# A change to a kernel

A Trainium2 kernel in raw Bass. Each change is traced through the code before it is run; then its result is given, and at the end why.

## The inputs

From the reference program:

~~~python
D_MODEL = 1024
BATCH = 1
SEQ = 512
DEPTH = 1
GRID_W = 64
CTX_LEN = 256
D_HYENA = 512
HYENA_ORDER = 2
FILTER_EMB = 33
FILTER_WIDTH = 64
FILTER_TARGET = 1e-2
FAST_DECAY_PCT = 0.3
SLOW_DECAY_PCT = 1.5
N_HEADS = 4
HEAD_DIM = 64
D_ATTN = N_HEADS * 2 * HEAD_DIM
ROPE_BASE = 10000.0
Q_BLOCK = 128
D_FF = ((8 * D_MODEL + 3 * 256 - 1) // (3 * 256)) * 256
EPS = 1e-6
OFF_Q = (HYENA_ORDER + 1) * D_HYENA
OFF_K = OFF_Q + D_ATTN
OFF_V = OFF_K + D_ATTN
OFF_G = OFF_V + D_ATTN
N_COLS = OFF_G + 2 * D_MODEL
DEPTH_2 = 2
N_MIXERS = 2
CHUNK = 128
GMLP_WIDTH = 2 * D_MODEL
GMLP_GROUPS = 8
GMLP_GROUP_DIM = GMLP_WIDTH // GMLP_GROUPS
FOX_HEAD_DIM = 64
FOX_HEADS = D_MODEL // FOX_HEAD_DIM
FOX_WIDTH = FOX_HEADS * FOX_HEAD_DIM
D_FF_2 = 4 * D_MODEL
N_GMLP = (DEPTH_2 + 1) // 2
N_FOX = DEPTH_2 // 2
RMS_EPS = 1e-6
LN_EPS = 1e-5
_drawn_inputs = setup_inputs
def setup_inputs(seed=0):
    out = dict(first_inputs(seed))
    for name, value in second_inputs(seed + 1).items():
        if name != "x":
            out[name + "_2"] = value
    return out
def setup_inputs(seed=0):
    import zlib
    import numpy as np
    out = dict(_drawn_inputs(seed))
    spreads = {}
    factors = {'g_mix_post': 2.955,
     'g_ffn_post': 3.081,
     'hy_conv_b': 8.0,
     'hy_f_b1': 3.416,
     'hy_f_b2': 2.826,
     'hy_f_freq': 8.0,
     'lambda_q1': 8.0,
     'lambda_k1': 8.0,
     'lambda_q2': 3.493,
     'att_subln_g': 4.174,
     'gmlp_ln_g_2': 7.426,
     'gmlp_ln_b_2': 7.322,
     'fox_q_g_2': 8.0,
     'fox_k_g_2': 8.0,
     'mix_norm_g_2': 3.221}
    for name, (base, spread) in spreads.items():
        noise = np.random.default_rng([zlib.crc32(name.encode()), seed]).standard_normal(out[name].shape)
        drawn = base * np.exp(spread * noise) if base else spread * noise
        out[name] = __import__('jax').numpy.asarray(drawn.astype(out[name].dtype))
    for name, factor in factors.items():
        out[name] = (out[name] * factor).astype(out[name].dtype)
    return out
~~~

## The kernel

This version passes the check below. Parts that the changes do not touch are left out, as marked.

~~~python
import math
from contextlib import ExitStack
import concourse.bass as bass
from concourse import mybir
F32 = mybir.dt.float32
F32R = mybir.dt.float32r
ALU = mybir.AluOpType
ACT = mybir.ActivationFunctionType
AX = mybir.AxisListType
P = 128
D = 1024
KD = D // P
L = 512
NT = L // P
CTX = 256
NKEY = L + CTX
KT = NKEY // P
HEADS = 4
HY = 512
HC = HY // P
FF = 2816
FC = FF // P
EPS = 1e-6
LN_EPS = 1e-5
LAM_INIT = 0.2
MAGIC = 12582912.0
RING = 4
ADA_T = 48
PHASES = [("hyena", 12, 12), ("qkv", 12, 12), ("mix", 24, 32), ("wout", 8, 8), ("gateup", 44, 44),
          ("down", 24, 8), ("g_in", 32, 32), ("g_out", 16, 8),
          ("up0a", 16, 16), ("dn0a", 16, 8), ("up0b", 16, 16), ("dn0b", 16, 8),
          ("fox", 32, 32), ("fox_out", 8, 8),
          ("up1a", 16, 16), ("dn1a", 16, 8), ("up1b", 16, 16), ("dn1b", 16, 8)]
TB, CB = {}, {}
_t, _c = 0, RING
for _n, _nt, _nc in PHASES:
    TB[_n], CB[_n] = _t, _c
    _t += _nt
    _c += _nc
TILES = _t
COLS, NCOLS = {}, 0
for _n, _w in [("g_mix_pre", 8), ("g_mix_post", 8), ("g_ffn_pre", 8), ("g_ffn_post", 8), ("b_ada", 96),
               ("conv_w", 36), ("conv_b", 12), ("subln", 1), ("ln_g", 16), ("ln_b", 16),
               ("mixn", 16), ("mlpn", 16), ("q_g", 1), ("k_g", 1), ("b_f", 1), ("c", 16),
               ("lam_q", 2), ("lam_k", 2), ("fb1", 1), ("fb2", 1), ("freq", 1)]:
    COLS[_n] = NCOLS
    NCOLS += _w
NORMS = ["mix_pre", "ctx", "mix_post", "ffn_pre", "ffn_post", "g_mix", "mlp0", "fox", "mlp1"]
def build(nc, a):
    ctx = ExitStack()
    with ctx:
        def sb(name, shape, dt=F32):
            return ctx.enter_context(nc.sbuf_tensor(name, shape, dt))
        def sem(name):
            return ctx.enter_context(nc.semaphore(name))
        def overlay(start, specs):
            with ExitStack() as s:
                if start:
                    s.enter_context(nc.sbuf_tensor(f"gap_{specs[0][0]}", [P, start // 4], F32))
                return [s.enter_context(nc.sbuf_tensor(n, sh, dt)) for n, sh, dt in specs]
        KB = 1024
        raw = [sb(f"w_raw{i}", [P, 8, P]) for i in range(RING)]
        whi = [sb(f"w_hi{i}", [P, 8, P], F32R) for i in range(RING)]
        wlo = [sb(f"w_lo{i}", [P, 8, P], F32R) for i in range(RING)]
        xT = sb("xT", [P, KD, L])
        cols = sb("cols", [P, NCOLS])
        ada = sb("ada", [P, ADA_T * 2])
        csil = sb("csil", [P, 16])
        ones = sb("ones", [P, P])
        ones_d = sb("ones_d", [P, P])
        ones_hd = sb("ones_hd", [P, P])
        blk64 = sb("blk64", [P, P])
        ident = sb("ident", [P, P])
        rot = sb("rot", [P, P])
        cmask = sb("cmask", [P, P])
        acol = sb("acol", [P, 64])
        small = sb("small", [P, 96])
        zcol = sb("zcol", [P, 1])
        epsc = sb("epsc", [P, 2])
        sq = [sb(f"sq{i}", [P, L]) for i in range(2)]
        tmp = [sb(f"tmp{i}", [P, L]) for i in range(2)]
        std = sb("std", [P, L])
        rstd = sb("rstd", [P, L])
        HB = 0
        BIG = 32 * KB
        hh, hl = overlay(HB, [("h_hi", [P, KD, L], F32R), ("h_lo", [P, KD, L], F32R)])
        fE, fO = overlay(HB, [("filt_e", [P, NT, 2 * HY], F32), ("filt_o", [P, NT, 2 * HY], F32)])
        (ff_out,) = overlay(HB, [("ff_out", [P, KD, L], F32)])
        (ghi,) = overlay(HB, [("gate_hi", [P, 16, L], F32R)])
        Gr0, Gs0, Gr1, Gs1 = overlay(BIG, [(n, [P, NT, HY], F32) for n in ("gr0", "gs0", "gr1", "gs1")])
        Gr, Gs = [Gr0, Gr1], [Gs0, Gs1]
        C0, S0, dec, fw3, zT, fw1, fw2, hd, targ, tn, fab = overlay(BIG + 32 * KB, [
            ("c_int", [P, NT, HY], F32), ("s_int", [P, NT, HY], F32), ("decay", [P, 5, HY], F32),
            ("fw3", [65, 2048], F32), ("zT", [33, L], F32), ("fw1", [33, 64], F32), ("fw2", [64, 64], F32),
            ("hd", [65, L], F32), ("targ", [64, L], F32), ("tn", [64, L], F32), ("fab", [P, 2, 2, HY], F32)])
        hb = overlay(BIG + 83 * KB, [("hbias", [1, 2, HY], F32)])[0]
        Cm, Sm, n0, n1, x2T, uT, pad0, pad1 = overlay(BIG + 32 * KB, [
            ("c_half", [P, NT, HY], F32), ("s_half", [P, NT, HY], F32), ("n0", [P, NT, HY], F32),
            ("n1", [P, NT, HY], F32), ("x2T", [P, HC, L], F32), ("uT", [P, 8, L], F32),
            ("pad0", [P, L + 2], F32), ("pad1", [P, L + 2], F32)])
        pads = [pad0, pad1]
        (pw,) = overlay(BIG + 72 * KB, [("pointwise", [P, 2, 4, L], F32)])
# ... lines 103 to 126 left out
        with ExitStack() as s:
            bank = [s.enter_context(nc.psum_tensor(f"bank{i}", [P, L], F32)) for i in range(8)]
        acc, aux = bank[0:4], bank[4:8]
        with ExitStack() as s:
            sc0, sc1, trT = (s.enter_context(nc.psum_tensor(n, [P, 2 * L], F32)) for n in ("scores0", "scores1", "weightsT"))
        scores = [sc0, sc1]
        w_landed = [sem(f"w_landed{i}") for i in range(RING)]
        w_hi, w_lo, w_used, ada_used, c_free = (sem(n) for n in ("w_hi", "w_lo", "w_used", "ada_used", "c_free"))
        d_cols, d_filt, d_dft, d_att, d_x, d_ws, d_wf, d_c, d_out, d_filt2 = (sem(n) for n in (
            "d_cols", "d_filt", "d_dft", "d_att", "d_x", "d_ws", "d_wf", "d_c", "d_out", "d_filt2"))
        consts, c_silu, ada_ready, lam_prod, lam_mm, lam_exp, lam_ready = (sem(n) for n in (
            "consts", "c_silu", "ada_ready", "lam_prod", "lam_mm", "lam_exp", "lam_ready"))
        f_mm, f_arg, f_sin, f_ab, f_eo, g_mm, g_used, f_dve, f_dec = (sem(n) for n in (
            "f_mm", "f_arg", "f_sin", "f_ab", "f_eo", "g_mm", "g_used", "f_dve", "f_dec"))
        nm_sq, nm_sum, nm_std, nm_rstd, nm_tmp, h_hi, h_lo, x_new = (sem(n) for n in (
            "nm_sq", "nm_sum", "nm_std", "nm_rstd", "nm_tmp", "h_hi_s", "h_lo_s", "x_new"))
        acol_ready = sem("acol_ready")
        hy_pad, hy_conv, hy_tr, hy_nat = (sem(n) for n in ("hy_pad", "hy_conv", "hy_tr", "hy_nat"))
# ... lines 145 to 163 left out
        x_sq, x_ss, x_std, x_qk, x_vt, x_vtr, x_vn, x_gt, x_s, x_mk, x_mx, x_p, x_rc, x_rd, x_pn, x_pt, x_pe, x_o, x_og, x_hi, x_lo = (
            sem(n) for n in ("x_sq", "x_ss", "x_std", "x_qk", "x_vt", "x_vtr", "x_vn", "x_gt", "x_s", "x_mk",
                             "x_mx", "x_p", "x_rc", "x_rd", "x_pn", "x_pt", "x_pe", "x_o", "x_og", "x_hi", "x_lo"))
        def col(name, k=0, n=1, rows=P):
            return cols[0:rows, COLS[name] + k:COLS[name] + k + n]
        ACOL = {"mix_pre": 0, "ctx": 8, "mix_post": 16, "ffn_pre": 24, "ffn_post": 32}
        def adac(part, k, which=0):
            m = (part * KD + k) * 2 + which
            return ada[:, m:m + 1]
# ... lines 173 to 185 left out
        def fox_steps(engine, step):
            step(0, None, 0)
            step(1, 0, 1)
            with engine.Fori(0, 3) as j:
                step(j * 2 + 2, j * 2 + 1, 0)
                step(j * 2 + 3, j * 2 + 2, 1)
            step(None, 7, 0)
        PRE = [n for n in NORMS if n not in ("mix_post", "ffn_post")]
        POST = ["mix_post", "ffn_post"]
        TAIL = "dn1b"
        block = ctx.enter_context(nc.Block())
        @block.sync
        def _(sp):
            sp.dma_start(cols[:], a["cols"]).then_inc(d_cols, 16)
            sp.dma_start(zT[:], a["zT"]).then_inc(d_filt, 16)
            sp.dma_start(fw1[:], a["fw1"]).then_inc(d_filt, 16)
            sp.dma_start(fw2[:], a["fw2"]).then_inc(d_filt, 16)
            sp.dma_start(fw3[:], a["fw3"]).then_inc(d_filt2, 16)
            sp.dma_start(dec[:], a["decay"]).then_inc(d_filt2, 16)
            sp.dma_start(hb[:], a["hbias"]).then_inc(d_filt2, 16)
            sp.dma_start(C0[:], a["dft"][0]).then_inc(d_filt2, 16)
            sp.dma_start(S0[:], a["dft"][1]).then_inc(d_filt2, 16)
            for s in range(RING):
                sp.dma_start(raw[s][:], a["w"][s:s + 1].rearrange("o p k n -> p (o k) n")).then_inc(w_landed[s], 16)
            with sp.Fori(1, ADA_T // RING) as i:
                for s in range(RING):
                    sp.wait_ge(ada_used, i * RING + (s - RING + 1))
                    sp.dma_start(raw[s][:], a["w"][bass.ds(i * RING + s, 1)].rearrange("o p k n -> p (o k) n")).then_inc(w_landed[s], 16)
            for s in range(RING):
                sp.wait_ge(ada_used, ADA_T - RING + s + 1)
                sp.dma_start(raw[s][:], a["w"][ADA_T + s:ADA_T + s + 1].rearrange("o p k n -> p (o k) n")).then_inc(w_landed[s], 16)
            with sp.Fori(1, TILES // RING) as i:
                for s in range(RING):
                    sp.wait_ge(w_lo, i * RING + (s - RING + 1))
                    sp.dma_start(raw[s][:], a["w"][bass.ds(i * RING + (s + ADA_T), 1)].rearrange("o p k n -> p (o k) n")).then_inc(w_landed[s], 16)
        @block.gpsimd
        def _(g):
            g.memset(ones[:], 1.0)
            g.memset(ones_d[:], 1.0 / D)
            g.memset(ones_hd[:], 1.0 / P)
            g.memset(zcol[:], 0.0)
            g.memset(epsc[:, 0:1], EPS)
            g.memset(epsc[:, 1:2], LN_EPS)
            g.memset(blk64[:], 0.0).then_inc(consts, 1)
            g.wait_ge(consts, 1)
            g.memset(blk64[0:64, 0:64], 1.0 / 64)
            g.memset(blk64[64:128, 64:128], 1.0 / 64).then_inc(consts, 1)
            with g.Fori(0, TB["g_in"] // RING) as i:
                for s in range(RING):
                    g.wait_ge(w_hi, i * RING + (s + 1))
                    g.tensor_tensor(wlo[s][:], raw[s][:], whi[s][:].bitcast(F32), ALU.subtract).then_inc(w_lo, 1)
            g.wait_ge(d_ws, 32)
            g.affine_select(out=wsT[:], in_=wsT[:], compare_op=ALU.is_ge, fill=0.0, base=0,
                            pattern=[[0, 8], [1, P]], channel_multiplier=-1).then_inc(gws, 1)
            with g.Fori(TB["g_in"] // RING, TILES // RING) as i:
                for s in range(RING):
                    g.wait_ge(w_hi, i * RING + (s + 1))
                    g.tensor_tensor(wlo[s][:], raw[s][:], whi[s][:].bitcast(F32), ALU.subtract).then_inc(w_lo, 1)
        @block.scalar
        def _(act):
            A = nc.scalar.activation
# ... lines 247 to 250 left out
            def one(ap):
                return ap.rearrange("p (o n) -> p o n", o=1)
            def hi_split(v, s, first=False):
                act.wait_ge(w_landed[s], v * 4 + (16 * (ADA_T // RING) + 16 - 4 * s))
                if not first:
                    act.wait_ge(w_used, v - (RING - 1))
                A(whi[s][:], raw[s][:], ACT.Copy).then_inc(w_hi, 1)
            roots = [0]
            def inverse_root(out, mean_square, done, eps=0, scale=1.0, W=L):
                A(std[:, 0:W], mean_square, ACT.Ln, bias=epsc[:, eps:eps + 1], scale=scale).then_inc(log_done, 1)
                roots[0] += 1
                act.wait_ge(log_done, roots[0])
                A(out, std[:, 0:W], ACT.Exp, scale=-0.5).then_inc(done, 1)
            def roots_table():
                act.preload_act_table_set("natural_log_exp_and_others")
            def norm_act(name):
                n = NORMS.index(name)
                act.wait_ge(nm_sum, n * KD + KD)
                W = norm_of(name)[5]
                inverse_root(rstd[:, 0:W], aux[3][:, 0:W], nm_std, W=W)
            def norm_apply_act(name):
                n = PRE.index(name)
                _, _, sh, hi_, _, W = norm_of(name)
                for k in range(KD):
                    act.wait_ge(nm_tmp, n * KD + k + 1)
                    A(hi_[:, k, :], tmp[k % 2][:, 0:W], ACT.Identity, bias=sh(k)).then_inc(h_hi, 1)
            act.wait_ge(d_cols, 16)
            A(csil[:], col("c", 0, 16), ACT.Silu).then_inc(c_silu, 1)
            for j in range(2):
                act.wait_ge(f_arg, j + 1)
                A(hd[0:64, :], tn[:], ACT.Sin).then_inc(f_sin, 1)
            roots_table()
            act.wait_ge(lam_mm, 1)
            A(small[:, 0:2], acc[1][:, 0:2], ACT.Exp).then_inc(lam_exp, 1)
            for q in range(8):
                o, f = q // 4, q % 4
                act.wait_ge(g_mm, q + 1)
                A(Gr[o][:, f, :], aux[2 * (q % 2)][:], ACT.Copy, scale=1.0 / HY)
                A(Gs[o][:, f, :], aux[2 * (q % 2) + 1][:], ACT.Copy, scale=1.0 / HY).then_inc(g_used, 1)
            act.wait_ge(g_mm, 8)
            act.dma_start(Cm[:], a["dft"][2]).then_inc(d_dft, 16)
# ... lines 292 to 296 left out
            for u in range(12):
# ... lines 298 to 302 left out
                if u == 0:
                    act.wait_ge(hy_pad, 1)
                if u >= 2:
                    act.wait_ge(hy_conv, u - 1)
# ... lines 307 to 311 left out
            for c in range(HC):
                act.wait_ge(hy_z, c + 1)
                A(zhi[:, c, :], tmp[c % 2][:], ACT.Copy).then_inc(hy_zhi, 1)
            act.wait_ge(hy_zlo, HC)
            act.dma_start(cxT[:], a["ctxT"]).then_inc(d_att, 16)
# ... lines 317 to 320 left out
            def v_natural(h):
                act.wait_ge(v_tr, h + 1)
                A(vN[:, h, 0:4, :], aux[2][:].rearrange("p (t n) -> p t n", t=4), ACT.Copy)
                A(vN[:, h, 4:6, :], aux[3][:, 0:CTX].rearrange("p (t n) -> p t n", t=2), ACT.Copy).then_inc(v_nat, 1)
# ... lines 325 to 434 left out
            def mlp_up(i, base, nbase):
                for s in range(RING):
                    v = i * RING + (base + s)
                    hi_split(v + 2, (s + 2) % RING)
                    act.wait_ge(w_used, v + 1)
                    A(sq[s % 2][:], acc[s][:], ACT.Relu).then_inc(c_free, 1)
                    act.wait_ge(m_rsq, i * RING + (nbase + s + 1))
                    A(mh[:, bass.ds(i * 4 + s, 1), :], tmp[s % 2][:].rearrange("p (o n) -> p o n", o=1), ACT.Copy).then_inc(m_rhi, 1)
            def mlp(layer, last):
                for half in range(2):
                    n = layer * 2 + half
                    with act.Fori(0, 4) as i:
                        mlp_up(i, TB[f"up{layer}{'ab'[half]}"], n * 16)
                    b = TB[f"dn{layer}{'ab'[half]}"]
                    for v in range(b, b + 16):
                        if v + 2 < TILES:
                            hi_split(v + 2, (v + 2) % RING)
# ... lines 452 to 470 left out
            def fox_act(g, a_, par):
# ... lines 472 to 476 left out
                def weights_out(n):
                    e, qi = n // 4, n % 4
                    act.wait_ge(x_pt, a_ * 8 + (n + 1))
                    A(fpT[:, e, 0:qi + 1, qi * P:(qi + 1) * P], aux[2][:, 0:(qi + 1) * P].rearrange("p (t n) -> p t n", n=P), ACT.Copy).then_inc(x_pe, 1)
                for n in range(8):
# ... lines 482 to 485 left out
                    if a_ is not None:
                        e, qi = n // 4, n % 4
                        W = (qi + 1) * P
# ... lines 489 to 525 left out
            def one_of(index):
                return bass.ds(index, 1)
# ... lines 528 to 540 left out
        def _(pe):
            mm = nc.tensor.matmul
            def tile(v, s, bank_, xh, xl, blocks=8, start=True, stop=True, last=True, first_block=0, free=None):
                pe.wait_ge(w_lo, v + 1)
                if free is not None:
                    pe.wait_ge(c_free, free)
                for k in range(blocks):
                    b = first_block + k
                    m1 = mm(bank_, whi[s][:, b, :], xh[k], start=start and k == 0, stop=False)
                    mm(bank_, whi[s][:, b, :], xl[k], start=False, stop=False)
                    m1 = mm(bank_, wlo[s][:, b, :], xh[k], start=False, stop=stop and k == blocks - 1)
                if last:
                    m1.then_inc(w_used, 1)
            def chunks(t, n0, n1):
                return [t[:, k, :] for k in range(n0, n1)]
            def norm_pe(name):
                n = NORMS.index(name)
                W = norm_of(name)[5]
                for k in range(KD):
                    pe.wait_ge(nm_sq, n * KD + k + 1)
                    mm(aux[3][:, 0:W], ones_d[:], sq[k % 2][:, 0:W], start=k == 0, stop=k == KD - 1).then_inc(nm_sum, 1)
            H = (chunks(hh, 0, KD), chunks(hl, 0, KD))
            pe.wait_ge(d_filt, 48)
            mm(aux[0][0:64, :], fw1[:], zT[:], start=True, stop=True).then_inc(f_mm, 1)
            pe.wait_ge(consts, 2)
            pe.wait_ge(lam_prod, 1)
            mm(acc[1][:, 0:2], ones[0:64, :], small[0:64, 4:6], start=True, stop=True).then_inc(lam_mm, 1)
            pe.wait_ge(f_sin, 1)
            mm(aux[1][0:64, :], fw2[:], hd[0:64, :], start=True, stop=True).then_inc(f_mm, 1)
            pe.wait_ge(f_sin, 2)
            pe.wait_ge(d_filt2, 80)
# ... lines 572 to 583 left out
                    pe.wait_ge(g_used, q - 1)
                for r, (mat, src) in enumerate(((C0, fE), (S0, fO))):
                    for t in range(NT):
                        m1 = mm(aux[2 * (q % 2) + r][:], mat[:, t, f * P:(f + 1) * P], src[:, t, o * HY:(o + 1) * HY],
                                start=t == 0, stop=t == NT - 1)
                m1.then_inc(g_mm, 1)
            pe.wait_ge(c_silu, 1)
            with pe.Fori(0, ADA_T // RING) as i:
                for s in range(RING):
                    pe.wait_ge(w_landed[s], i * 16 + 16)
                    for k in range(KD):
                        m1 = mm(acc[0][:, bass.ds(i * 8 + 2 * s, 2)], raw[s][:, k, :], csil[:, 2 * k:2 * k + 2],
                                start=k == 0, stop=k == KD - 1)
                    m1.then_inc(ada_used, 1)
            pe.wait_ge(g_used, 8)
            norm_pe("mix_pre")
            pe.wait_ge(h_lo, KD)
            pe.wait_ge(c_free, RING)
            for u in range(12):
                tile(u, u % 4, acc[u % 4][:], *H, free=CB["hyena"] + u - 3)
# ... lines 604 to 636 left out
            def rotate(u):
                pe.wait_ge(c_free, CB["qkv"] + u + 1)
                if u:
                    pe.wait_ge(q_done, u)
                mm(aux[2][:], rot[:], qe[:, u % 2, 0:L], start=True, stop=True).then_inc(q_rot, 1)
            def v_transposes(h):
                pe.wait_ge(c_free, CB["qkv"] + h + 9)
                pe.wait_ge(kv_ev, h + 5)
                if h == 0:
                    pe.wait_ge(q_done, 8)
                else:
                    pe.wait_ge(v_nat, h)
                for t in range(KT):
                    b = aux[2] if t < 4 else aux[3]
                    m1 = nc.tensor.transpose(b[:, (t % 4) * P:(t % 4 + 1) * P], qe[:, h % 2, t * P:(t + 1) * P], ident[:])
                m1.then_inc(v_tr, 1)
# ... lines 653 to 674 left out
                def score(qi):
                    for m in range(2):
                        n = (h * NT + qi) * 2 + m
                        if n >= 2:
                            pe.wait_ge(a_p, n - 1)
                        r = slice(64 * m, 64 * m + 64)
                        mm(scores[m][:, 0:L], qT[r, h, qi * P:(qi + 1) * P], kT[r, h, 0:L], start=True, stop=True)
                        mm(scores[m][:, L:NKEY], qT[r, h, qi * P:(qi + 1) * P], kT[r, h, L:NKEY], start=True, stop=True).then_inc(a_s, 1)
                def weights_t(qi):
                    n = h * NT + qi
                    pe.wait_ge(a_cm, n + 1)
                    if n:
                        pe.wait_ge(a_ev, n)
                    for t in range(KT):
                        m1 = nc.tensor.transpose(trT[:, t * P:(t + 1) * P], pp[:, qi % 2, 0, t * P:(t + 1) * P], ident[:])
                    m1.then_inc(a_tr, 1)
# ... lines 691 to 739 left out
            def g_in(first):
                with pe.Fori(0, 4) as i:
                    for s in range(4):
                        tile(i * 4 + (TB["g_in"] + first + s), s, acc[s][:], *H, free=i * 4 + (CB["g_in"] + first + s - 3))
# ... lines 744 to 755 left out
            def spatial(c):
                pe.wait_ge(gvn, c + 1)
                if c >= 4:
                    pe.wait_ge(gta, c - 3)
                for t in range(NT):
                    m1 = mm(acc[c % 4][:, t * P:(t + 1) * P], vn[:, c % 2, t * P:(t + 1) * P], wsT[:, c // 2, :], start=True, stop=True)
                m1.then_inc(gsp, 1)
# ... lines 763 to 774 left out
            def wide(name, xh, xl):
                with pe.Fori(0, 2) as i:
                    for cc in range(4):
                        for part in range(2):
                            tile(i * 8 + (TB[name] + 2 * cc + part), (2 * cc + part) % 4, acc[cc][:], chunks(xh, 8 * part, 8 * part + 8),
                                 chunks(xl, 8 * part, 8 * part + 8), start=part == 0, stop=part == 1,
                                 free=i * 4 + (CB[name] + cc - 3) if part == 0 else None)
            wide("g_out", ghi, glo)
            def mlp(layer):
                for half in range(2):
                    up, dn = f"up{layer}{'ab'[half]}", f"dn{layer}{'ab'[half]}"
                    pe.wait_ge(c_free, CB[up])
                    with pe.Fori(0, 4) as i:
                        for s in range(4):
                            tile(i * 4 + (TB[up] + s), s, acc[s][:], *H, free=i * 4 + (CB[up] + s - 3))
                    pe.wait_ge(c_free, CB[dn])
                    pe.wait_ge(m_rlo, 16 * (layer * 2 + half + 1))
                    wide(dn, mh, ml)
# ... lines 793 to 806 left out
                def half(n):
                    s, part = n // 2, n % 2
                    if part == 0 and not (isinstance(g, int) and g == 0):
                        freed, count = ((x_qk, g * 2 - 1), (x_qk, g * 2), (x_vt, g), (x_gt, g))[s]
                        pe.wait_ge(freed, count)
                    if n == 6:
                        pe.wait_ge(x_std, g * 2 + 2)
                    tile(g * RING + (TB["fox"] + s), s, acc[s][:], chunks(hh, 4 * part, 4 * part + 4), chunks(hl, 4 * part, 4 * part + 4),
                         blocks=4, first_block=4 * part, start=part == 0, stop=part == 1, last=part == 1)
                def score(n):
                    e, qi = n // 4, n % 4
                    if n == 0:
                        pe.wait_ge(x_qk, a_ * 2 + 2)
                        pe.wait_ge(d_crow[ap_], a_ * 32 + (64 if ap_ == 0 else 32))
                    if n >= 2:
                        pe.wait_ge(x_p, a_ * 8 + (n - 1))
                    mm(aux[qi % 2][:, 0:(qi + 1) * P], qa[:, ap_, e, qi * P:(qi + 1) * P], ka[:, ap_, e, 0:(qi + 1) * P],
                       start=True, stop=True).then_inc(x_s, 1)
                def weights_t(n):
                    e, qi = n // 4, n % 4
                    pe.wait_ge(x_pn, a_ * 8 + (n + 1))
                    if n:
                        pe.wait_ge(x_pe, a_ * 8 + n)
                    for t in range(qi + 1):
                        m1 = nc.tensor.transpose(aux[2][:, t * P:(t + 1) * P], fp[:, qi % 2, t * P:(t + 1) * P], ident[:])
                    m1.then_inc(x_pt, 1)
                def out(e):
                    pe.wait_ge(x_pe, a_ * 8 + (4 * e + 4))
                    if g is not None:
                        pe.wait_ge(x_std, g * 2 + 1) if e == 0 else pe.wait_ge(x_vn, g + 1)
                    r = slice(64 * e, 64 * e + 64)
                    for t in range(NT):
                        m1 = mm(aux[3][r, t * P:L], fvn[:, ap_, t, r], fpT[:, e, t, t * P:L], start=t == 0, stop=t == NT - 1)
                    m1.then_inc(x_o, 1)
# ... lines 841 to 879 left out
        def _(v):
            V = nc.vector
            TT = V.tensor_tensor
            STT = V.scalar_tensor_tensor
            step = [0]
            def then(ins):
                step[0] += 1
                ins.then_inc(v_step, 1)
                v.wait_ge(v_step, step[0])
            def one(ap):
                return ap.rearrange("p (o n) -> p o n", o=1)
            def norm_dve(name):
                n = NORMS.index(name)
                src, W = norm_of(name)[0], norm_of(name)[5]
                for k in range(KD):
                    if k >= 2:
                        v.wait_ge(nm_sum, n * KD + k - 1)
                    TT(sq[k % 2][:, 0:W], src[:, k, 0:W], src[:, k, 0:W], ALU.mult).then_inc(nm_sq, 1)
                v.wait_ge(nm_std, n + 1)
            def norm_apply(name):
                n = PRE.index(name)
                src, g, sh, hi_, lo_, W = norm_of(name)
                def lo_of(k):
                    v.wait_ge(h_hi, n * KD + k + 1)
                    STT(out=lo_[:, k, :], in0=tmp[k % 2][:, 0:W], scalar=sh(k), in1=hi_[:, k, :].bitcast(F32), op0=ALU.add,
                        op1=ALU.subtract).then_inc(h_lo, 1)
                for k in range(KD):
                    if k >= 2:
                        lo_of(k - 2)
                        v.wait_ge(h_lo, n * KD + k - 1)
                    STT(out=tmp[k % 2][:, 0:W], in0=src[:, k, :], scalar=g(k), in1=rstd[:, 0:W], op0=ALU.mult, op1=ALU.mult).then_inc(nm_tmp, 1)
                lo_of(KD - 2)
                lo_of(KD - 1)
                v.wait_ge(h_lo, n * KD + KD)
            def residual(name):
                src, g = norm_of(name)[0:2]
                for k in range(KD):
                    then(STT(out=tmp[k % 2][:], in0=src[:, k, :], scalar=g(k), in1=rstd[:], op0=ALU.mult, op1=ALU.mult))
                    m1 = TT(xT[:, k, :], xT[:, k, :], tmp[k % 2][:], ALU.add)
                    if k == KD - 1:
                        then(m1)
            V.memset(hd[64:65, :], 1.0)
            V.memset(pad0[:, 0:1], 0.0)
            V.memset(pad0[:, L + 1:L + 2], 0.0)
            V.memset(pad1[:, 0:1], 0.0)
            V.memset(pad1[:, L + 1:L + 2], 0.0).then_inc(hy_pad, 1)
            v.wait_ge(d_cols, 16)
            TT(small[0:64, 4:6], col("lam_q", 0, 2, 64), col("lam_k", 0, 2, 64), ALU.mult).then_inc(lam_prod, 1)
            TT(small[:, 6:7], col("subln"), col("subln"), ALU.bypass) if False else None
            V.tensor_scalar(small[:, 6:7], col("subln"), 1.0 - LAM_INIT, None, ALU.mult)
            V.tensor_scalar(small[:, 7:8], col("q_g"), 0.125, None, ALU.mult)
            for j in range(2):
                v.wait_ge(f_mm, j + 1)
                then(V.tensor_scalar(targ[:], aux[j][0:64, :], col(("fb1", "fb2")[j], rows=64), col("freq", rows=64), ALU.add, ALU.mult))
                then(V.tensor_scalar(tn[:], targ[:], 1.0 / (2 * math.pi), MAGIC, ALU.mult, ALU.add))
                then(V.tensor_scalar(tn[:], tn[:], -MAGIC, None, ALU.add))
                then(STT(out=targ[:], in0=tn[:], scalar=-6.28125, in1=targ[:], op0=ALU.mult, op1=ALU.add))
                then(STT(out=targ[:], in0=tn[:], scalar=-(2 * math.pi - 6.28125), in1=targ[:], op0=ALU.mult, op1=ALU.add))
                V.tensor_scalar(tn[:], targ[:], 3.1415925, -3.1415925, ALU.min, ALU.max).then_inc(f_arg, 1)
            v.wait_ge(lam_exp, 1)
            then(TT(small[:, 2:3], small[:, 1:2], small[:, 0:1], ALU.subtract))
            then(V.tensor_scalar(small[:, 3:4], small[:, 2:3], -LAM_INIT, None, ALU.add))
            v.wait_ge(d_filt2, 80)
            for p in range(8):
                o, t = p // 4, p % 4
                v.wait_ge(f_ab, p + 1)
                TT(fab[:, p % 2, 0, :], aux[2 * (p % 2)][:], dec[:, t, :], ALU.mult)
                m1 = TT(fab[:, p % 2, 1, :], aux[2 * (p % 2) + 1][:], dec[:, 4 if t == 0 else t, :], ALU.mult)
                m1.then_inc(f_dec, 1)
                v.wait_ge(f_dec, p + 1)
                TT(fO[:, t, o * HY:(o + 1) * HY], fab[:, p % 2, 0, :], fab[:, p % 2, 1, :], ALU.subtract)
                m1 = TT(fE[:, t, o * HY:(o + 1) * HY], fab[:, p % 2, 0, :], fab[:, p % 2, 1, :], ALU.add)
                if t == 0:
                    then(m1)
                    m1 = TT(fE[0:1, 0, o * HY:(o + 1) * HY], fE[0:1, 0, o * HY:(o + 1) * HY], hb[:, o, :], ALU.add)
                m1.then_inc(f_eo, 1)
            v.wait_ge(ada_used, ADA_T)
            m1 = TT(ada[:], acc[0][:, 0:2 * ADA_T], col("b_ada", 0, 96), ALU.add)
            m1.then_inc(c_free, RING)
            v.wait_ge(c_free, RING)
            am = ada[:].rearrange("p (m w) -> p m w", w=2)
            STT(out=acol[:, 0:8], in0=am[:, 8:16, 0], scalar=1.0, in1=col("g_mix_pre", 0, 8), op0=ALU.add, op1=ALU.mult)
            STT(out=acol[:, 8:16], in0=am[:, 8:16, 1], scalar=1.0, in1=col("g_mix_pre", 0, 8), op0=ALU.add, op1=ALU.mult)
            TT(acol[:, 16:24], am[:, 16:24, 0], col("g_mix_post", 0, 8), ALU.mult)
            STT(out=acol[:, 24:32], in0=am[:, 32:40, 0], scalar=1.0, in1=col("g_ffn_pre", 0, 8), op0=ALU.add, op1=ALU.mult)
            then(TT(acol[:, 32:40], am[:, 40:48, 0], col("g_ffn_post", 0, 8), ALU.mult))
            v.wait_ge(d_x, 64)
            v.wait_ge(consts, 2)
            norm_dve("mix_pre")
            norm_apply("mix_pre")
            for u in range(12):
                v.wait_ge(c_free, CB["hyena"] + u + 1)
                p = pads[u % 2]
# ... lines 973 to 975 left out
                then(STT(out=tmp[1][:], in0=p[:, 1:L + 1], scalar=w(1), in1=tmp[0][:], op0=ALU.mult, op1=ALU.add))
                STT(out=dst, in0=p[:, 2:L + 2], scalar=w(2), in1=tmp[1][:], op0=ALU.mult, op1=ALU.add).then_inc(hy_conv, 1)
            v.wait_ge(hy_nat, 8)
            def z_lo(c):
                v.wait_ge(hy_zhi, c + 1)
                TT(zlo[:, c, :], tmp[c % 2][:], zhi[:, c, :].bitcast(F32), ALU.subtract).then_inc(hy_zlo, 1)
            for o in range(2):
                for f in range(4):
# ... lines 984 to 994 left out
                for t in range(NT):
# ... lines 996 to 998 left out
                    else:
                        if t >= 2:
                            z_lo(t - 2)
                            v.wait_ge(hy_zlo, t - 1)
                        TT(tmp[t % 2][:], acc[t][:], x2T[:, t, :], ALU.mult).then_inc(hy_z, 1)
            z_lo(2)
            z_lo(3)
# ... lines 1006 to 1049 left out
            def evacuate(name, dst, n_tiles, add=False):
                with v.Fori(0, 2) as i:
                    for s in range(4):
                        v.wait_ge(w_used, i * (4 * n_tiles) + (TB[name] + n_tiles * (s + 1)))
                        d = dst[:, bass.ds(i * 4 + s, 1), :]
                        if add:
                            TT(d, one(acc[s][:]), d, ALU.add).then_inc(c_free, 1)
                        else:
                            V.tensor_copy(d, one(acc[s][:])).then_inc(c_free, 1)
                v.wait_ge(c_free, CB[name] + 8)
# ... lines 1060 to 1084 left out
            def g_lo(c):
                v.wait_ge(ghis, c + 1)
                TT(glo[:, c, :], gt[:, c % 2, 1, :], ghi[:, c, :].bitcast(F32), ALU.subtract).then_inc(glos, 1)
# ... lines 1088 to 1100 left out
            def mlp(layer):
                for half in range(2):
                    n = 16 * (layer * 2 + half)
                    with v.Fori(0, 4) as i:
                        for s in range(4):
                            v.wait_ge(c_free, i * 4 + (CB[f"up{layer}{'ab'[half]}"] + s + 1))
                            TT(tmp[s % 2][:], sq[s % 2][:], sq[s % 2][:], ALU.mult).then_inc(m_rsq, 1)
                            v.wait_ge(m_rhi, i * 4 + (n + s + 1))
                            TT(ml[:, bass.ds(i * 4 + s, 1), :], one(tmp[s % 2][:]), mh[:, bass.ds(i * 4 + s, 1), :].bitcast(F32),
                               ALU.subtract).then_inc(m_rlo, 1)
                    evacuate(f"dn{layer}{'ab'[half]}", xT, 2, add=True)
# ... lines 1112 to 1123 left out
            def fox_dve(g, a_, par):
                ap_ = 1 - par
                def head_out(e):
                    if e == 0:
                        v.wait_ge(x_sg, a_ + 1)
                    v.wait_ge(x_o, a_ * 2 + (e + 1))
                    r = slice(64 * e, 64 * e + 64)
                    TT(fog[r, :], aux[3][r, :], fsg[r, ap_, :], ALU.mult).then_inc(x_og, 1)
                def normalize(s):
                    rs = (std, rstd)[s]
                    v.wait_ge(x_std, g * 2 + (s + 1))
                    for e in range(2):
                        r = slice(64 * e, 64 * e + 64)
                        g_ = small[r, 7:8] if s == 0 else cols[r, COLS["k_g"]:COLS["k_g"] + 1]
                        m1 = STT(out=(qa, ka)[s][0:64, par, e, :], in0=acc[s][r, :], scalar=g_, in1=rs[r, :], op0=ALU.mult, op1=ALU.mult)
                    m1.then_inc(x_qk, 1)
                    v.wait_ge(x_qk, g * 2 + (s + 1))
                for n in range(8):
                    if a_ is not None:
                        e, qi = n // 4, n % 4
                        W = (qi + 1) * P
# ... lines 1145 to 1177 left out
def _tables(np):
# ... lines 1179 to 1205 left out
    return {n: np.ascontiguousarray(x.astype(np.float32)) for n, x in out.items()}
def _blocks(np, w):
    k, m = w.shape
    return w.reshape(k // P, P, m // P, P).transpose(2, 1, 0, 3)
def _layout(np, x):
    w_in = _blocks(np, x["w_in"][0])
    gate, up = _blocks(np, x["w_ffn_gate"][0]), _blocks(np, x["w_ffn_up"][0])
    hy_up, att_up = _blocks(np, x["w_hy_up"][0]), _blocks(np, x["w_att_up"][0])
    down = _blocks(np, x["w_ffn_down"][0])
    g_in, g_out = _blocks(np, x["gmlp_w_in_2"][0]), _blocks(np, x["gmlp_w_out_2"][0])
    fox = _blocks(np, x["fox_w_in_2"][0][:, :4096])
    n = ADA_T + TILES
    w = np.zeros((n, P, 8, P), np.float32)
    w[:ADA_T] = _blocks(np, x["w_ada"][0])
    w[ADA_T:ADA_T + 24] = w_in[:24]
    b = ADA_T + TB["mix"]
    w[b:b + 24:3] = w_in[24:32]
    w[b + 1:b + 24:3] = w_in[32:40]
    w[b + 2:b + 24:3, :, :4] = hy_up
    w[b + 2:b + 24:3, :, 4:] = att_up
# ... lines 1226 to 1237 left out
    def wide(name, m):
        b = ADA_T + TB[name]
        w[b:b + 16:2] = m[:, :, :8]
        w[b + 1:b + 16:2] = m[:, :, 8:]
# ... lines 1242 to 1253 left out
    cols = np.zeros((P, NCOLS), np.float32)
    def put(name, v, off=0, rows=P):
        v = np.asarray(v).reshape(-1, rows).T
        cols[:rows, COLS[name] + off:COLS[name] + off + v.shape[1]] = v
    for name in ("g_mix_pre", "g_mix_post", "g_ffn_pre", "g_ffn_post"):
        put(name, x[name][0])
    c0 = COLS["b_ada"]
    cols[:, c0:c0 + 96:2] = cols[:, c0 + 1:c0 + 96:2] = x["b_ada"][0].reshape(48, P).T
    put("conv_w", x["hy_conv_w"][0])
    put("conv_b", x["hy_conv_b"][0])
    put("subln", x["att_subln_g"][0])
    put("ln_g", x["gmlp_ln_g_2"][0])
    put("ln_b", x["gmlp_ln_b_2"][0])
    put("mixn", x["mix_norm_g_2"])
    put("mlpn", x["mlp_norm_g_2"])
    for name, src in (("q_g", "fox_q_g_2"), ("k_g", "fox_k_g_2")):
        cols[:64, COLS[name]] = cols[64:, COLS[name]] = x[src][0]
    put("b_f", x["fox_b_f_2"][0], rows=16)
    c0 = COLS["c"]
    cols[:, c0:c0 + 16:2] = x["c"][0].reshape(8, P).T
    cols[:, c0 + 1:c0 + 16:2] = x["c_ctx"].reshape(8, P).T
    for j in (1, 2):
        put("lam_q", x[f"lambda_q{j}"][0], j - 1, 64)
        put("lam_k", x[f"lambda_k{j}"][0], j - 1, 64)
    put("fb1", x["hy_f_b1"][0], rows=64)
    put("fb2", x["hy_f_b2"][0], rows=64)
    put("freq", x["hy_f_freq"][0], rows=64)
    def chunked(m):
        return np.ascontiguousarray(m.T.reshape(-1, P, m.shape[0]).transpose(1, 0, 2))
    return {
        "w": w, "cols": cols, "xT": chunked(x["x"][0]), "ctxT": chunked(x["ctx"][0]),
        "fw1": x["hy_f_w1"][0], "fw2": x["hy_f_w2"][0], "fw3": np.concatenate([x["hy_f_w3"][0], x["hy_f_b3"]]),
        "hbias": x["hy_bias"],
        "ws": np.ascontiguousarray(x["gmlp_w_s_2"][0].transpose(2, 0, 1)),
        "bs": np.ascontiguousarray(np.broadcast_to(x["gmlp_b_s_2"], (P, 8, P))),
        "wf": np.ascontiguousarray(x["fox_w_in_2"][0][:, 4096:].reshape(KD, P, 16).transpose(1, 0, 2)),
    }
def kernel(**inputs):
    import numpy as np
    import concourse.bacc as bacc
# ... lines 1294 to 1298 left out
    for n, v in arrays.items():
        given[f"in_{n}"] = np.ascontiguousarray(v)
        args[n] = nc.dram_tensor(f"in_{n}", v.shape, F32, kind="ExternalInput").ap()
    args["scratch"] = nc.dram_tensor("scratch", (2, 16, L), F32, kind="Internal").ap()
    args["out"] = nc.dram_tensor("out", (P, KD, L), F32, kind="ExternalOutput").ap()
# ... lines 1304 to 1307 left out
~~~

## The check

Each version is built for the chip and then run in the instruction-level simulator with its race detector on. The run must end, and the outputs must be finite and agree with the reference within bounds. A version can fail by a data race, a semaphore race, a deadlock, NaN or inf, wrong values, a read of memory that it has not written, or a refusal by the build. The simulator fills memory that was never written with NaN and refuses most reads of bytes that still belong to an earlier tile. The race detector takes semaphore waits and drains, with what follows from them, as order. Queue order serves between TensorE's matmuls and transposes, except in the row-tile case below; on another engine it does not order a compute instruction's write after an earlier compute instruction's read, whatever the distance. It also counts as data races, when nothing orders them, two engines on one PSUM bank and 32-partition quadrant, reads included; two matmuls from different row tiles of one tiling mode into one bank and quadrant; and two Pool instructions in which different Q7 cores both read or both write the same 16 partitions, the cores being counted from each operand's start partition. A wait on an engine's compute instruction covers its earlier compute instructions. Most reads of SBUF or PSUM bytes last written under another tensor's name are refused, padding included.

## Change 1, to the kernel above

~~~diff
--- before.py
+++ after.py
@@ -26,6 +26,7 @@
 MAGIC = 12582912.0
 RING = 4
 ADA_T = 48
+ADA_P = 1
 PHASES = [("hyena", 12, 12), ("qkv", 12, 12), ("mix", 24, 32), ("wout", 8, 8), ("gateup", 44, 44),
           ("down", 24, 8), ("g_in", 32, 32), ("g_out", 16, 8),
           ("up0a", 16, 16), ("dn0a", 16, 8), ("up0b", 16, 16), ("dn0b", 16, 8),
@@ -39,9 +40,9 @@
     _c += _nc
 TILES = _t
 COLS, NCOLS = {}, 0
-for _n, _w in [("g_mix_pre", 8), ("g_mix_post", 8), ("g_ffn_pre", 8), ("g_ffn_post", 8), ("b_ada", 96),
+for _n, _w in [("g_mix_pre", 8), ("g_mix_post", 8), ("g_ffn_pre", 8), ("g_ffn_post", 8), ("b_ada", 48),
                ("conv_w", 36), ("conv_b", 12), ("subln", 1), ("ln_g", 16), ("ln_b", 16),
-               ("mixn", 16), ("mlpn", 16), ("q_g", 1), ("k_g", 1), ("b_f", 1), ("c", 16),
+               ("mixn", 16), ("mlpn", 16), ("q_g", 1), ("k_g", 1), ("b_f", 1),
                ("lam_q", 2), ("lam_k", 2), ("fb1", 1), ("fb2", 1), ("freq", 1)]:
     COLS[_n] = NCOLS
     NCOLS += _w
@@ -65,7 +66,6 @@
         xT = sb("xT", [P, KD, L])
         cols = sb("cols", [P, NCOLS])
         ada = sb("ada", [P, ADA_T * 2])
-        csil = sb("csil", [P, 16])
         ones = sb("ones", [P, P])
         ones_d = sb("ones_d", [P, P])
         ones_hd = sb("ones_hd", [P, P])
@@ -77,10 +77,12 @@
         small = sb("small", [P, 96])
         zcol = sb("zcol", [P, 1])
         epsc = sb("epsc", [P, 2])
-        sq = [sb(f"sq{i}", [P, L]) for i in range(2)]
-        tmp = [sb(f"tmp{i}", [P, L]) for i in range(2)]
+        work = sb("work", [P, 4, L])
+        sq = [work[:, i, :] for i in range(2)]
+        tmp = [work[:, 2 + i, :] for i in range(2)]
         std = sb("std", [P, L])
         rstd = sb("rstd", [P, L])
+        cvec = work[:].rearrange("p (w a) n -> p w (a n)", w=2)
         HB = 0
         BIG = 32 * KB
         hh, hl = overlay(HB, [("h_hi", [P, KD, L], F32R), ("h_lo", [P, KD, L], F32R)])
@@ -93,7 +95,7 @@
             ("c_int", [P, NT, HY], F32), ("s_int", [P, NT, HY], F32), ("decay", [P, 5, HY], F32),
             ("fw3", [65, 2048], F32), ("zT", [33, L], F32), ("fw1", [33, 64], F32), ("fw2", [64, 64], F32),
             ("hd", [65, L], F32), ("targ", [64, L], F32), ("tn", [64, L], F32), ("fab", [P, 2, 2, HY], F32)])
-        hb = overlay(BIG + 83 * KB, [("hbias", [1, 2, HY], F32)])[0]
+        hb, prod = overlay(BIG + 83 * KB, [("hbias", [1, 2, HY], F32), ("ada_prod", [P, D], F32)])
         Cm, Sm, n0, n1, x2T, uT, pad0, pad1 = overlay(BIG + 32 * KB, [
             ("c_half", [P, NT, HY], F32), ("s_half", [P, NT, HY], F32), ("n0", [P, NT, HY], F32),
             ("n1", [P, NT, HY], F32), ("x2T", [P, HC, L], F32), ("uT", [P, 8, L], F32),
@@ -134,6 +136,7 @@
         w_hi, w_lo, w_used, ada_used, c_free = (sem(n) for n in ("w_hi", "w_lo", "w_used", "ada_used", "c_free"))
         d_cols, d_filt, d_dft, d_att, d_x, d_ws, d_wf, d_c, d_out, d_filt2 = (sem(n) for n in (
             "d_cols", "d_filt", "d_dft", "d_att", "d_x", "d_ws", "d_wf", "d_c", "d_out", "d_filt2"))
+        d_cvec = sem("d_cvec")
         consts, c_silu, ada_ready, lam_prod, lam_mm, lam_exp, lam_ready = (sem(n) for n in (
             "consts", "c_silu", "ada_ready", "lam_prod", "lam_mm", "lam_exp", "lam_ready"))
         f_mm, f_arg, f_sin, f_ab, f_eo, g_mm, g_used, f_dve, f_dec = (sem(n) for n in (
@@ -197,6 +200,7 @@
         @block.sync
         def _(sp):
             sp.dma_start(cols[:], a["cols"]).then_inc(d_cols, 16)
+            sp.dma_start(cvec, a["cvec"]).then_inc(d_cvec, 16)
             sp.dma_start(zT[:], a["zT"]).then_inc(d_filt, 16)
             sp.dma_start(fw1[:], a["fw1"]).then_inc(d_filt, 16)
             sp.dma_start(fw2[:], a["fw2"]).then_inc(d_filt, 16)
@@ -274,8 +278,9 @@
                 for k in range(KD):
                     act.wait_ge(nm_tmp, n * KD + k + 1)
                     A(hi_[:, k, :], tmp[k % 2][:, 0:W], ACT.Identity, bias=sh(k)).then_inc(h_hi, 1)
+            act.wait_ge(d_cvec, 16)
+            A(cvec, cvec, ACT.Silu).then_inc(c_silu, 1)
             act.wait_ge(d_cols, 16)
-            A(csil[:], col("c", 0, 16), ACT.Silu).then_inc(c_silu, 1)
             for j in range(2):
                 act.wait_ge(f_arg, j + 1)
                 A(hd[0:64, :], tn[:], ACT.Sin).then_inc(f_sin, 1)
@@ -587,14 +592,6 @@
                         m1 = mm(aux[2 * (q % 2) + r][:], mat[:, t, f * P:(f + 1) * P], src[:, t, o * HY:(o + 1) * HY],
                                 start=t == 0, stop=t == NT - 1)
                 m1.then_inc(g_mm, 1)
-            pe.wait_ge(c_silu, 1)
-            with pe.Fori(0, ADA_T // RING) as i:
-                for s in range(RING):
-                    pe.wait_ge(w_landed[s], i * 16 + 16)
-                    for k in range(KD):
-                        m1 = mm(acc[0][:, bass.ds(i * 8 + 2 * s, 2)], raw[s][:, k, :], csil[:, 2 * k:2 * k + 2],
-                                start=k == 0, stop=k == KD - 1)
-                    m1.then_inc(ada_used, 1)
             pe.wait_ge(g_used, 8)
             norm_pe("mix_pre")
             pe.wait_ge(h_lo, KD)
@@ -925,7 +922,6 @@
             V.memset(pad1[:, L + 1:L + 2], 0.0).then_inc(hy_pad, 1)
             v.wait_ge(d_cols, 16)
             TT(small[0:64, 4:6], col("lam_q", 0, 2, 64), col("lam_k", 0, 2, 64), ALU.mult).then_inc(lam_prod, 1)
-            TT(small[:, 6:7], col("subln"), col("subln"), ALU.bypass) if False else None
             V.tensor_scalar(small[:, 6:7], col("subln"), 1.0 - LAM_INIT, None, ALU.mult)
             V.tensor_scalar(small[:, 7:8], col("q_g"), 0.125, None, ALU.mult)
             for j in range(2):
@@ -939,8 +935,21 @@
             v.wait_ge(lam_exp, 1)
             then(TT(small[:, 2:3], small[:, 1:2], small[:, 0:1], ALU.subtract))
             then(V.tensor_scalar(small[:, 3:4], small[:, 2:3], -LAM_INIT, None, ALU.add))
+            am = ada[:].rearrange("p (m w) -> p m w", w=2)
+            def modulation(t0, t1):
+                for t in range(t0, t1):
+                    v.wait_ge(w_landed[t % RING], 16 * (t // RING) + 16)
+                    for which in range(2 if t < 16 else 1):
+                        m1 = STT(out=prod[:], in0=raw[t % RING][:].rearrange("p k n -> p (k n)"), scalar=1.0, in1=cvec[:, which, :],
+                                 op0=ALU.mult, op1=ALU.mult, accum_out=am[:, t, which:which + 1])
+                        if which == 0 and t < 16:
+                            then(m1)
+                    m1.then_inc(ada_used, 1)
+                    v.wait_ge(ada_used, t + 1)
+            v.wait_ge(c_silu, 1)
             v.wait_ge(d_filt2, 80)
             for p in range(8):
+                modulation(p * ADA_P, (p + 1) * ADA_P)
                 o, t = p // 4, p % 4
                 v.wait_ge(f_ab, p + 1)
                 TT(fab[:, p % 2, 0, :], aux[2 * (p % 2)][:], dec[:, t, :], ALU.mult)
@@ -953,11 +962,10 @@
                     then(m1)
                     m1 = TT(fE[0:1, 0, o * HY:(o + 1) * HY], fE[0:1, 0, o * HY:(o + 1) * HY], hb[:, o, :], ALU.add)
                 m1.then_inc(f_eo, 1)
-            v.wait_ge(ada_used, ADA_T)
-            m1 = TT(ada[:], acc[0][:, 0:2 * ADA_T], col("b_ada", 0, 96), ALU.add)
-            m1.then_inc(c_free, RING)
+            modulation(ADA_P * 8, ADA_T)
+            TT(am[:, :, 0], am[:, :, 0], col("b_ada", 0, 48), ALU.add)
+            TT(am[:, 0:16, 1], am[:, 0:16, 1], col("b_ada", 0, 16), ALU.add).then_inc(c_free, RING)
             v.wait_ge(c_free, RING)
-            am = ada[:].rearrange("p (m w) -> p m w", w=2)
             STT(out=acol[:, 0:8], in0=am[:, 8:16, 0], scalar=1.0, in1=col("g_mix_pre", 0, 8), op0=ALU.add, op1=ALU.mult)
             STT(out=acol[:, 8:16], in0=am[:, 8:16, 1], scalar=1.0, in1=col("g_mix_pre", 0, 8), op0=ALU.add, op1=ALU.mult)
             TT(acol[:, 16:24], am[:, 16:24, 0], col("g_mix_post", 0, 8), ALU.mult)
@@ -1216,7 +1224,7 @@
     fox = _blocks(np, x["fox_w_in_2"][0][:, :4096])
     n = ADA_T + TILES
     w = np.zeros((n, P, 8, P), np.float32)
-    w[:ADA_T] = _blocks(np, x["w_ada"][0])
+    w[:ADA_T] = x["w_ada"][0].T.reshape(ADA_T, P, 8, P)
     w[ADA_T:ADA_T + 24] = w_in[:24]
     b = ADA_T + TB["mix"]
     w[b:b + 24:3] = w_in[24:32]
@@ -1257,8 +1265,7 @@
         cols[:rows, COLS[name] + off:COLS[name] + off + v.shape[1]] = v
     for name in ("g_mix_pre", "g_mix_post", "g_ffn_pre", "g_ffn_post"):
         put(name, x[name][0])
-    c0 = COLS["b_ada"]
-    cols[:, c0:c0 + 96:2] = cols[:, c0 + 1:c0 + 96:2] = x["b_ada"][0].reshape(48, P).T
+    put("b_ada", x["b_ada"][0])
     put("conv_w", x["hy_conv_w"][0])
     put("conv_b", x["hy_conv_b"][0])
     put("subln", x["att_subln_g"][0])
@@ -1269,9 +1276,6 @@
     for name, src in (("q_g", "fox_q_g_2"), ("k_g", "fox_k_g_2")):
         cols[:64, COLS[name]] = cols[64:, COLS[name]] = x[src][0]
     put("b_f", x["fox_b_f_2"][0], rows=16)
-    c0 = COLS["c"]
-    cols[:, c0:c0 + 16:2] = x["c"][0].reshape(8, P).T
-    cols[:, c0 + 1:c0 + 16:2] = x["c_ctx"].reshape(8, P).T
     for j in (1, 2):
         put("lam_q", x[f"lambda_q{j}"][0], j - 1, 64)
         put("lam_k", x[f"lambda_k{j}"][0], j - 1, 64)
@@ -1284,6 +1288,7 @@
         "w": w, "cols": cols, "xT": chunked(x["x"][0]), "ctxT": chunked(x["ctx"][0]),
         "fw1": x["hy_f_w1"][0], "fw2": x["hy_f_w2"][0], "fw3": np.concatenate([x["hy_f_w3"][0], x["hy_f_b3"]]),
         "hbias": x["hy_bias"],
+        "cvec": np.ascontiguousarray(np.broadcast_to(np.stack([x["c"][0], x["c_ctx"].reshape(-1)]), (P, 2, D))),
         "ws": np.ascontiguousarray(x["gmlp_w_s_2"][0].transpose(2, 0, 1)),
         "bs": np.ascontiguousarray(np.broadcast_to(x["gmlp_b_s_2"], (P, 8, P))),
         "wf": np.ascontiguousarray(x["fox_w_in_2"][0][:, 4096:].reshape(KD, P, 16).transpose(1, 0, 2)),
~~~

### Trace

1. The diff, hunk by hunk.
 - `ADA_P = 1` is new. `COLS` shrinks `b_ada` to 48 and drops `c`.
 - `csil` goes. `sq` and `tmp` become slices of one `work` tensor, and `cvec` is a view of all of it.
 - `overlay(BIG + 83 * KB, ...)` now holds `hbias` and the new `ada_prod` [P, 1024].
 - Semaphore `d_cvec` is new, with a sync DMA into `cvec`.
 - ScalarE applies Silu to `cvec` in place and increments `c_silu`.
 - PE loses the ada loop: its waits on `c_silu` and `w_landed[s]`, its writes of `acc[0]`, and its increments of `ada_used`.
 - VectorE loses a dead line and gains `modulation`, called once per filter trip and then for the rest. The bias add becomes two instructions.
 - On the host, `w[:ADA_T]` is transposed, `b_ada` goes through `put`, the `c` columns go, and `cvec` is added.

2. Host layout. `w_ada` is [1024, 6144]. `.T.reshape(48, 128, 8, 128)` gives tile t, partition p = output column t*128+p, free = 1024 input rows. `cvec` is [P, 2, 1024], with row 0 `c` and row 1 `c_ctx`. The product summed along the free dimension is the wanted dot product. `put("b_ada")` gives [128, 48], with column t holding outputs t*128+p, so it matches `am[:, t, 0]`. The layout closes.

3. View of `work`. "p (w a) n -> p w (a n)" with w=2 gives rows 0-1 (both `sq`) as which=0 and rows 2-3 (both `tmp`) as which=1, 1024 wide each. Does anything write `sq` or `tmp` before the last modulation? The first printed writers are `norm_dve("mix_pre")` for `sq` and `norm_apply` for `tmp`, both on VectorE after `v.wait_ge(ada_used, t + 1)` with t=47. That wait orders the earlier reads before those writes.

4. Silu and the DMA. ScalarE waits `d_cvec` 16 and works in place, one element to one element. VectorE waits `c_silu` 1 before its first use. `d_cols` is still waited for afterwards on ScalarE. Closed.

5. `modulation`, by hand.
 - t=0: wait `w_landed[0]` >= 16; which=0 writes `prod` and `am[:,0,0]`, and `then` waits for it; which=1 writes `prod` and `am[:,0,1]`, increments `ada_used` to 1, and the wait is met.
 - t=4: wait `w_landed[0]` >= 32. Sync issued that load after `ada_used` >= 1 (i=1, s=0: 4+0-4+1=1). One load per slot semaphore is in flight.
 - t=17: only which=0, `ada_used` becomes 18.
 - t=47: wait `w_landed[3]` >= 192, `ada_used` becomes 48. Sync's final refills wait for 45..48, so raw slots are not overwritten early.
 Successive writes of `prod` are separated by completion waits.

6. Operand legality. The two tensor inputs are in SBUF at partition 0, the accumulator output is one fp32 column in SBUF, and the sizes are 1024 throughout. The Trainium skill's vector pages describe an accumulator output as a second instruction writing that column. Its reduction operator on this builder is not printed; no fault can be rested on it.

7. Could the moved work deadlock? VectorE's `modulation` call at filter trip p adds only the need for raw tile p, which depends on VectorE's own earlier `ada_used` increments and on Sync. Sync issues `cvec`, the filter data and four tiles before any wait. PE's filter work needs VectorE's `f_dec`/`f_eo` increments, which are only delayed. PE then waits `g_used` 8, fed by ScalarE from `g_mm`. None of the printed waits returns to `modulation`. Trip 7 uses tile 7, and `modulation(8, 48)` follows the loop. No cycle appears.

8. `ada` coverage. Columns `am[:, 0:48, 0]` and `am[:, 0:16, 1]` are written. `acol` reads `am[:, 8:16, 1]` and otherwise column 0, all covered. The last accumulations and the bias reads are separated by the `ada_used` wait. The two adds touch disjoint columns, and `v.wait_ge(c_free, RING)` covers both. `c_free` still reaches 4 with no other increment before it, and `norm_of` is left out but its context shift would be in parts 0-1.

9. PSUM. `acc[0]` loses its ada use. `acc[1]` is written by the lambda matmul, read by ScalarE before `lam_exp`, and rewritten by hyena tile 1 long after, behind `h_lo`. Closed.

10. Bytes of the new `prod`. Offsets from the overlay base, less BIG:
 - Filter overlay, starting at 32 KiB: c_int to 40, s_int to 48, decay to 58, fw3 to 66, zT to 68, fw1 and fw2 to 68.5, hd to 70.5, targ to 72.5, tn to 74.5, fab to 82.5.
 - `hbias`: 83 to 87 KiB. `ada_prod`: 87 to 91 KiB, bytes 89088 to 93184.
 It clears every filter buffer. The other overlay at 32 KiB must be compared too.

11. Hyena overlay: c_half to 40, s_half to 48, n0 to 56, n1 to 64, x2T to 72, uT (16 KiB) to 88, then pad0 from byte 90112 for 2056 bytes, and pad1 from 92168 before any rounding. So `ada_prod` covers the last KiB of uT, all of pad0, and about the first 1000 bytes of pad1. Rounding pad sizes up to 32 bytes would move pad1 only to 92192, still inside.

12. Is anything in those ranges live across `modulation`? `V.memset(pad0[:, 0:1], 0.0)` writes byte 90112, `pad0[:, L + 1:L + 2]` writes 92164, and `pad1[:, 0:1]` writes about 92168. All three run at the start of the VectorE stream, before trip p=0. Every STT of `modulation` writes all 1024 elements of `prod`, over all three borders. Only `pad1[:, L + 1:L + 2]` at about 94220 survives. In the old version hbias ended at 87 KiB, below the pads.

13. Are the borders rewritten? No printed memset of them follows. ScalarE's pad fill is in left-out lines, but its `act.wait_ge(hy_pad, 1)` shows reliance on the early zeros, and `hy_pad` is raised before any modulation. The printed convolution at u=0 reads `p[:, 2:L + 2]`, with p = pad0, and so includes byte 92164, last written under the name `ada_prod`. The check refuses such a read. Without that rule, the border would hold a product instead of zero.

14. Could a race be reported earlier? Memset and `prod` writes are both on VectorE, and many `then` waits lie between them, covering the memsets. ScalarE's writes of the pad interior come after hyena tile 0, behind `h_lo`, which follows the whole modulation. uT is rewritten by the convolutions after the same chain. No unordered pair is seen.

15. Weighing. Layout, counts, slots and the `work` alias close. The certain fault is that scratch `ada_prod` lies over the zero borders of the pads. The forecast is that the simulator refuses the first hyena convolution's read of pad0, whose border bytes belong to `ada_prod`; wrong convolution edges would be the second form of the same fault.

Verdict before the run: it reads memory that it has not written, or goes out of bounds (chance of passing: 4 in 100).

### Result

The version read memory that it had not written, or went out of bounds.

~~~text
RuntimeError: Attempt to read data for sbuf tensor pad0 (id: 68) accessed memory that's potentially conflicting with
  - ada_prod (line 61, 
~~~

## Trying a fix

Steps 11 to 13 found this fault: `pad0` is the tensor read and `ada_prod` the last writer of its border bytes; the message is cut after that. The repair must zero both pads after the last `modulation`, before the convolutions. That mends `pad1` too and moves no buffer.

~~~diff
--- before.py
+++ after.py
@@ -917,8 +917,4 @@
                         then(m1)
             V.memset(hd[64:65, :], 1.0)
-            V.memset(pad0[:, 0:1], 0.0)
-            V.memset(pad0[:, L + 1:L + 2], 0.0)
-            V.memset(pad1[:, 0:1], 0.0)
-            V.memset(pad1[:, L + 1:L + 2], 0.0).then_inc(hy_pad, 1)
             v.wait_ge(d_cols, 16)
             TT(small[0:64, 4:6], col("lam_q", 0, 2, 64), col("lam_k", 0, 2, 64), ALU.mult).then_inc(lam_prod, 1)
@@ -964,4 +960,8 @@
                 m1.then_inc(f_eo, 1)
             modulation(ADA_P * 8, ADA_T)
+            V.memset(pad0[:, 0:1], 0.0)
+            V.memset(pad0[:, L + 1:L + 2], 0.0)
+            V.memset(pad1[:, 0:1], 0.0)
+            V.memset(pad1[:, L + 1:L + 2], 0.0).then_inc(hy_pad, 1)
             TT(am[:, :, 0], am[:, :, 0], col("b_ada", 0, 48), ALU.add)
             TT(am[:, 0:16, 1], am[:, 0:16, 1], col("b_ada", 0, 16), ALU.add).then_inc(c_free, RING)
~~~

The last `ada_used` wait orders every write of `prod` before the memsets, and the later `c_free` wait covers them before any convolution. `hy_pad` still reaches 1 once, so ScalarE passes at u=0. No size or other count moves. What remains is a left-out early wait on `hy_pad`, which could deadlock, or a fault in the later phases that the refusal hid, such as wrong sums. Both look unlikely. Chance of passing: 87 in 100.

The patched version passed the check.

The run confirms that zeroing the borders of both pads after `modulation(ADA_P * 8, ADA_T)` closes the fault, and that no left-out wait on `hy_pad` deadlocks; the patched version was not run on a chip. It cures the fault: the borders hold zeros when read. No part of the change is given up. `ada_prod` still overlaps the pads.

## Why change 1 failed

The rule comes from the check's text: most reads of SBUF or PSUM bytes last written under another tensor's name are refused. In the passing kernel the early memsets were safe because `hbias` ends at 87 KiB, below the pads, and no printed line wrote the borders in between. A chip would be harmed too (not run), since the code leaves products, not zeros, in three of the four pad borders.

The trace in hindsight. The forecast was right, by the true cause. Steps 10 to 13 decided it and hold: laying `ada_prod` against the second overlay as well as the filter one, then asking who last wrote the border bytes. Step 13 rested partly on left-out lines for the pad fill and for the absence of a later memset; the refused read, and the pass once only the memsets had moved, bear it out. Step 6 left the accumulator's reduction open, and the patched version, which leaves it alone, settles it for the simulator. The wrong edges named in step 15 are the same fault, and are absent from the patched version.

To carry over. When a new scratch buffer is added to hand-placed overlays, compare its byte range with every overlay at those addresses, including small constants set early and read late, and where they overlap check that the scratch's last write comes before those constants are written, or its first write after their last read.
